# A change to a kernel

A Trainium2 kernel in Tile. Each change is traced through the code before it is run; then its result is given, and at the end why.

## The inputs

From the reference program:

~~~python
D_MODEL = 1024
BATCH = 1
SEQ = 1024
DEPTH = 2
EPS = 1e-6
GRID_W = 64
D_MIX = D_MODEL
HEAD_DIM = 64
ATT_HEADS = (D_MIX // 2) // HEAD_DIM
ATT_KV_HEADS = 2
ATT_GROUP = ATT_HEADS // ATT_KV_HEADS
ATT_WIDTH = ATT_HEADS * HEAD_DIM
KV_WIDTH = ATT_KV_HEADS * HEAD_DIM
ATT_SCALE = HEAD_DIM ** -0.5
Q_BLOCK = 128
ROPE_THETA = 10000.0
ROPE_AXIS_DIM = HEAD_DIM // 2
HGRN_WIDTH = D_MIX // 4
HGRN_DK = 64
HGRN_DV = 64
HGRN_HEADS = HGRN_WIDTH // HGRN_DV
HGRN_CHUNK = 16
CONV_WIDTH = D_MIX - ATT_WIDTH - HGRN_WIDTH
CONV_KERNEL = 31
CONV_PAD = (CONV_KERNEL - 1) // 2
D_FF = 4 * D_MODEL
IN_COLS = ATT_WIDTH + 2 * KV_WIDTH + 5 * HGRN_WIDTH + 2 * CONV_WIDTH
kernel_name = "hybrid_parallel_heads_encoder"
_drawn_inputs = setup_inputs
def setup_inputs(seed: int = 0) -> dict:
    key = jax.random.key(seed)
    ks = jax.random.split(key, 16)
    n = lambda k, shape: jax.random.normal(k, shape, jnp.float32)
    return {
        "x": n(ks[0], (BATCH, SEQ, D_MODEL)),
        "w_in": n(ks[1], (DEPTH, D_MODEL, IN_COLS)) * D_MODEL ** -0.5,
        "w_out": n(ks[2], (DEPTH, D_MIX, D_MODEL)) * D_MIX ** -0.5,
        "norm_mix": 1.0 + 0.05 * n(ks[3], (DEPTH, D_MODEL)),
        "norm_mlp": 1.0 + 0.05 * n(ks[4], (DEPTH, D_MODEL)),
        "q_norm": 1.0 + 0.05 * n(ks[5], (DEPTH, HEAD_DIM)),
        "k_norm": 1.0 + 0.05 * n(ks[6], (DEPTH, HEAD_DIM)),
        "hgrn_lb_fwd": 0.5 * n(ks[7], (DEPTH, HGRN_WIDTH)),
        "hgrn_lb_bwd": 0.5 * n(ks[8], (DEPTH, HGRN_WIDTH)),
        "hgrn_norm": 1.0 + 0.05 * n(ks[9], (DEPTH, HGRN_WIDTH)),
        "conv_w": n(ks[10], (DEPTH, CONV_KERNEL, CONV_WIDTH)) * CONV_KERNEL ** -0.5,
        "conv_b": 0.02 * n(ks[11], (DEPTH, CONV_WIDTH)),
        "conv_ln_g": 1.0 + 0.05 * n(ks[12], (DEPTH, CONV_WIDTH)),
        "conv_ln_b": 0.02 * n(ks[13], (DEPTH, CONV_WIDTH)),
        "w_mlp_in": n(ks[14], (DEPTH, D_MODEL, D_FF)) * D_MODEL ** -0.5,
        "w_mlp_out": n(ks[15], (DEPTH, D_FF, D_MODEL)) * D_FF ** -0.5,
    }
def setup_inputs(seed=0):
    import zlib
    import numpy as np
    out = dict(_drawn_inputs(seed))
    spreads = {}
    factors = {'q_norm': 8.0, 'k_norm': 8.0, 'hgrn_norm': 2.9, 'conv_b': 3.613, 'conv_ln_b': 7.071}
    for name, (base, spread) in spreads.items():
        noise = np.random.default_rng([zlib.crc32(name.encode()), seed]).standard_normal(out[name].shape)
        drawn = base * np.exp(spread * noise) if base else spread * noise
        out[name] = __import__('jax').numpy.asarray(drawn.astype(out[name].dtype))
    for name, factor in factors.items():
        out[name] = (out[name] * factor).astype(out[name].dtype)
    return out
~~~

## The kernel

This version passes the check below. Parts that the changes do not touch are left out, as marked.

~~~python
from contextlib import ExitStack
import numpy as np
import concourse.bass as bass
import concourse.tile as tile
from concourse import mybir
from concourse._compat import with_exitstack
F32 = mybir.dt.float32
F32R = mybir.dt.float32r
I32 = mybir.dt.int32
U8 = mybir.dt.uint8
AF = mybir.ActivationFunctionType
ALU = mybir.AluOpType
AX = mybir.AxisListType
P = 128
L = 1024
DM = 1024
KT = DM // P
DFF = 4096
DEPTH = 2
ZT = 20
EPS = 1e-6
CK = 31
CPAD = 15
LEVELS = (2, 4, 8, 16, 32, 64)
NPAIR = DFF // P // 2
SG = 4
NAMES = ("M1", "M2", "M5", "M3", "M6", "M7", "M4")
ZORDER = (16, 18, 17, 19, 6, 10, 12, 14, 8, 5, 4, 0, 1, 2, 3, 7, 11, 13, 15, 9)
PAR = {}
_n = 0
for _name, _w in (
    ("nmix", 8), ("nmlp", 8), ("qn", 1), ("kn", 1), ("lbf", 2), ("lbb", 2), ("hn", 2),
    ("cw", 2 * CK), ("cb", 2), ("lg", 2), ("lb", 2),
):
    PAR[_name] = (_n, _w)
    _n += _w
NPAR = _n
@with_exitstack
def tile_hybrid_trunk(
    ctx: ExitStack,
    tc: tile.TileContext,
    xin: bass.AP,
# ... lines 43 to 51 left out
):
    nc = tc.nc
    cnt = [0]
    def nm(s):
        cnt[0] += 1
        return f"{s}_{cnt[0]}"
    class Pool:
        def __init__(self, name, side="left", space=None):
            self.st = ExitStack()
            kw = {} if space is None else {"space": space}
            if space is None:
                kw["side"] = side
            self.p = self.st.enter_context(tc.tile_pool(name=nm(name), bufs=1, **kw))
        def t(self, shape, tag, bufs=1, dt=F32):
            return self.p.tile(list(shape), dt, tag=tag, name=nm(tag), bufs=bufs)
        def close(self):
            self.st.close()
    dram = Pool("dram", space=bass.MemoryType.DRAM)
    psum = Pool("psum", space=bass.MemoryType.PSUM)
    cst = Pool("cst")
    wp = Pool("wp")
    sp_ = Pool("sp")
    for p in (dram, psum, cst, wp, sp_):
        ctx.callback(p.close)
    mixd = dram.t([4, P, L], "mixd")
    xd = dram.t([KT, P, L], "xd")
    qd = dram.t([4, P, L], "qd")
    kd = dram.t([P, L], "kd")
    gd = dram.t([2, P, L], "gd")
    xmd = dram.t([KT, P, L], "xmd")
    ad = dram.t([DFF // P // 2, 7, P, 512], "ad")
    def ps2():
        return psum.t([P, 2, 512], "S2", bufs=2)
    def psc():
        return psum.t([P, 512], "c", bufs=2)
    def pse():
        return psum.t([P, 512], "e", bufs=2)
    def tmp(shape=(P, L), dt=F32):
        return sp_.t(shape, "tmp", bufs=4, dt=dt)
    def x8(shape=(P, L), dt=F32):
        return sp_.t(shape, "x8", bufs=8, dt=dt)
    par = cst.t([P, DEPTH, NPAR], "par")
    cons = cst.t([P, 260], "cons")
    masks = cst.t([P, len(LEVELS), P], "masks", dt=U8)
    ident = cons[:, 0:128]
    hsel = cons[:, 128:130]
    ones = cons[:, 130:131]
    mean_w = cons[:, 131:132]
    same_head = cons[:, 132:260]
    def pv(l, name, i=0, w=1):
        o, n = PAR[name]
        return par[:, l, o + i : o + i + w]
    lbt = cst.t([P, DEPTH, 2, 2], "lbt")
    oml = cst.t([P, DEPTH, 2, 2], "oml")
    e_ = cst.t([P, DEPTH, 2, 2], "lbe")
    m_ = cst.t([P, 2, 2], "lbm")
    def lower_bounds():
# ... lines 109 to 112 left out
        for l in range(DEPTH):
            nc.vector.tensor_tensor(e_[:, l], lbv[l], m_, op=ALU.subtract)
        nc.scalar.activation(e_, e_, AF.Exp)
        nc.vector.tensor_tensor(m_, e_[:, 0], e_[:, 1], op=ALU.add)
        nc.vector.reciprocal(m_, m_)
        for l in range(DEPTH):
            nc.vector.tensor_tensor(e_[:, l], e_[:, l], m_, op=ALU.mult)
        nc.vector.tensor_tensor(lbt[:, 0], e_[:, 0], e_[:, 0], op=ALU.subtract)
        nc.vector.tensor_tensor(m_, e_[:, 0], e_[:, 1], op=ALU.add)
        nc.vector.tensor_tensor(lbt[:, 1], m_, e_[:, 0], op=ALU.subtract)
        nc.vector.tensor_scalar(oml, lbt, -1.0, 1.0, op0=ALU.mult, op1=ALU.add)
    def rstd(src, n, scale):
        a = cst.t([P, 16], "nwa", bufs=2)[:, :n]
        y = cst.t([P, 16], "nwy", bufs=3)[:, :n]
        t = cst.t([P, 16], "nwt", bufs=2)[:, :n]
        nc.vector.tensor_scalar(a, src, scale, EPS, op0=ALU.mult, op1=ALU.add)
        nc.vector.tensor_scalar(y.bitcast(I32), a.bitcast(I32), -0.5, 1597463007.0, op0=ALU.mult, op1=ALU.add)
        for _ in range(3):
            nc.vector.scalar_tensor_tensor(t, y, -0.5, y, op0=ALU.mult, op1=ALU.mult)
            nc.vector.tensor_tensor(t, t, a, op=ALU.mult)
            nc.vector.scalar_tensor_tensor(y, t, 1.5, y, op0=ALU.add, op1=ALU.mult)
        return y
    def tok_sums(dst, src, rhs):
        n = rhs.shape[1]
        for tt in range(8):
            nc.tensor.matmul(
                dst[:, tt * n : (tt + 1) * n], src[:, tt * P : (tt + 1) * P], rhs, start=True, stop=True
            )
    def widen(compact, heads):
        w = tmp((P, 8, heads, P // heads))
        nc.scalar.activation(
            w,
            compact.rearrange("p (a b) -> p a b", b=heads).unsqueeze(3).to_broadcast([P, 8, heads, P // heads]),
            AF.Copy,
        )
        return w.rearrange("p a b c -> p a (b c)")
    def flip(w, half):
        b = pse()
        for q in range(4):
            nc.tensor.transpose(b[:, q * P : (q + 1) * P], w[:, half * 4 + q], ident)
        return b
# ... lines 154 to 157 left out
    def wnext(ahead=2):
        wahead(ahead + 1)
        return wready.pop(0)
    def wahead(n):
        while wsrc and len(wready) < n:
            wready.append(wtile(*wsrc.pop(0)))
    def wtile(src, eng):
        raw = wp.t([P, 1024], "raw", bufs=2)
        nc.sync.dma_start(raw, src)
        hi = wp.t([P, 1024], "whi", bufs=3, dt=F32R)
        lo = wp.t([P, 1024], "wlo", bufs=3, dt=F32R)
        nc.scalar.activation(hi, raw, AF.Copy)
        eng.tensor_tensor(lo, raw, hi.bitcast(F32), op=ALU.subtract)
        return hi, lo
    def split(x, hi, lo, g=None, eng=nc.vector):
        if g is None:
            nc.scalar.activation(hi, x, AF.Copy)
            eng.tensor_tensor(lo, x, hi.bitcast(F32), op=ALU.subtract)
        else:
            nc.scalar.activation(hi, x, AF.Copy, scale=g)
            nc.vector.scalar_tensor_tensor(lo, x, g, hi.bitcast(F32), op0=ALU.mult, op1=ALU.subtract)
    def dense(*a):
        drain(dense_steps(*a))
    def dense_steps(zp, whi, wlo, xs, order=range(KT)):
        order = list(order)
        for k in order:
# ... lines 184 to 193 left out
    def norm_stats(ssq):
        sp = pse()
        tok_sums(sp, ssq, ones)
        rc = cst.t([P, 8], "Rc", bufs=2)
        nc.vector.tensor_copy(rc, rstd(sp[:, 0:8], 8, 1.0 / DM))
        w = widen(rc, 1)
        rb = sp_.t([P, L], "Rb")
        for h in range(2):
            nc.scalar.activation(rb[:, h * 512 : (h + 1) * 512], flip(w, h), AF.Copy)
        return rc, rb
    class Norm:
        def __init__(self, gain, ssq=None):
            self.xs, self.gain, self.order, self.sums = [None] * KT, gain, [], 0
            self.ssq = tmp() if ssq is None else ssq
        def add(self, k, x, sq=True):
            xh = xsp.t([P, L], "xs", bufs=16, dt=F32R)
            xl = xsp.t([P, L], "xs", bufs=16, dt=F32R)
            split(x, xh, xl, self.gain(k))
            self.xs[k] = (xh, xl)
            self.order.append(k)
            if sq:
                self.square(x)
        def square(self, x, eng=nc.gpsimd):
            if self.sums == 0:
                nc.scalar.activation(self.ssq, x, AF.Square)
            else:
                sq = tmp()
                nc.scalar.activation(sq, x, AF.Square)
                eng.tensor_tensor(self.ssq, self.ssq, sq, op=ALU.add)
            self.sums += 1
        def done(self):
            self.rc, self.rb = norm_stats(self.ssq)
            return self.rc, self.rb
        def sum_rows(self):
            all_ones = tmp((P, P))
            nc.gpsimd.memset(all_ones, 1.0)
            for half in halves(self.ssq):
                s = pse()
                nc.tensor.matmul(s, all_ones, half, start=True, stop=True)
                nc.scalar.activation(half, s, AF.Copy)
            return self.ssq
    def halves(t):
        return t[:, 0:512], t[:, 512:1024]
    def drain(gen):
        for _ in gen:
            pass
# ... lines 240 to 247 left out
        norm.add(k, xk[k], sq=False)
# ... lines 249 to 251 left out
    for l in range(DEPTH):
        src_d = xin if l == 0 else xd
        xs = norm.xs
        hg = Pool("hg", side="right")
        zcols = list(ZORDER)
        def norm_now(got=[]):
            if not got:
                got.append(norm.done())
            return got[0]
        def zsteps(col, then):
            assert zcols.pop(0) == col
            whi, wlo = wnext()
            if col == ZORDER[2]:
                zp = [psc(), psc()]
            else:
                zp = ps2()
            yield from dense_steps(zp, whi, wlo, xs, norm.order)
            then(zp if type(zp) is list else zp.rearrange("p a b -> p (a b)"))
            yield
        def ztile(col):
            got = []
            drain(zsteps(col, got.append))
            return got[0]
        def evac(zp, dst):
            rb = norm_now()[1]
            if type(zp) is list:
                for o, z, b in zip(halves(dst), zp, halves(rb)):
                    nc.vector.tensor_tensor(o, z, b, op=ALU.mult)
            else:
                nc.vector.tensor_tensor(dst, zp, rb, op=ALU.mult)
# ... lines 282 to 313 left out
        def conv_all():
            yield from conv(0)
            yield from conv(1)
            yield from conv_tail(ys)
# ... lines 318 to 353 left out
        class Hgrn:
            def __init__(self, ls, mid=lambda: None):
                self.ls = ls
                X = self.X = hg.t([P, 4, L], "X")
                T = self.T = hg.t([P, 2, L], "T")
# ... lines 359 to 424 left out
            def scores(self, lev):
                X = self.X
# ... lines 427 to 457 left out
            def core(self):
# ... lines 459 to 491 left out
                for d in range(2):
                    U = pse()
# ... lines 494 to 564 left out
        def rope(x):
            sh = tmp()
            nc.vector.stream_shuffle(sh, x, swap)
            nc.gpsimd.tensor_tensor(x, x, ropeC, op=ALU.mult)
            nc.vector.tensor_tensor(sh, sh, ropeS, op=ALU.mult)
            nc.vector.tensor_tensor(x, x, sh, op=ALU.add)
        VS = []
        def vpart(zp):
            v = tmp()
            evac(zp, v)
            yield
            VS[:] = [x8((P, 8, P), dt=F32R) for _ in range(2)]
            for hf in range(2):
# ... lines 578 to 582 left out
                for g in range(2):
# ... lines 584 to 588 left out
                    )
        def kpart(zp):
            kz = tmp()
            evac(zp, kz)
# ... lines 593 to 606 left out
        nqc = cst.t([P, 4, 16], "nqc")
        def qpart(zp, j):
            qz = tmp()
            sq = tmp()
# ... lines 611 to 626 left out
        def qkv():
            rest = []
            def start(part):
                rest.append(part)
                next(part)
            for col, part in [(5, vpart), (4, kpart)] + [(j, lambda zp, j=j: qpart(zp, j)) for j in range(4)]:
                for k, _ in enumerate(zsteps(col, lambda zp: start(part(zp)))):
                    if k == 2 and rest:
                        drain(rest.pop(0))
                    yield
            drain(rest.pop(0))
# ... lines 638 to 644 left out
        KH, KL = [], []
        def keys(g):
            kk = tmp()
            nc.sync.dma_start(kk[0:64], kd[64 * g : 64 * g + 64])
            nc.sync.dma_start(kk[64:128], kd[64 * g : 64 * g + 64])
            kh = x8(dt=F32R)
            kl = x8(dt=F32R)
            split(kk, kh, kl)
            KH.append(kh)
            KL.append(kl)
        units = [(h, half, qt) for h in range(8) for half in range(2) for qt in range(4)]
        QSs, Ps, PTs, mrs = {}, {}, {}, {}
        def att_query(hf):
# ... lines 658 to 664 left out
            QS = ap_.t([P, 512], "QS", bufs=2, dt=F32R) if QS is None else QS.bitcast(F32R)
# ... lines 666 to 669 left out
        def att_scores(u):
            h, half, qt = units[u]
            j, hh, g = h // 2, h % 2, h // 4
            S = ps2()
            qs = QSs[u // 4][:, qt * P : (qt + 1) * P]
            for kk, first in ((KH[g], True), (KL[g], False)):
                for hb in range(2):
                    nc.tensor.matmul(
                        S[:, hb, :], qs, kk[:, hb * 512 : (hb + 1) * 512], start=first, stop=not first
                    )
            mx = cst.t([P, 4], "mx", bufs=4)
            ci = (half * 4 + qt) * 2 + hh
            if u == 0:
                Pt = x8((P, 2, 512))
            elif u == 1:
                Pt = hg.t([P, 2, 512], "m4", bufs=5)
            else:
                Pt = ap_.t([P, 2, 512], "P", bufs=3)
            nc.vector.tensor_scalar(
                Pt, S, nqc[:, j, ci : ci + 1], 3.0e38, op0=ALU.mult, op1=ALU.min, accum_out=mx[:, 1:2]
            )
            nc.scalar.activation(Pt, Pt, AF.Exp, bias=mx[:, 1:2], scale=-1.0, accum_out=mx[:, 2:3])
            nc.vector.reciprocal(mx[:, 3:4], mx[:, 2:3])
            nc.gpsimd.tensor_scalar(Pt, Pt, mx[:, 3:4], 0.0, op0=ALU.mult, op1=ALU.add)
            Ps[u] = Pt
        att_query(0)
# ... lines 696 to 698 left out
        drain(cg)
        xsp.close()
        ap_ = Pool("att")
        keys(1)
        def att_flip(u, hb):
# ... lines 704 to 709 left out
            for q in range(4):
                nc.tensor.transpose(t[:, q * P : (q + 1) * P], Pt[:, hb, q * P : (q + 1) * P], ident)
            hi = ph[:, :, (u % 2) * P : (u % 2 + 1) * P]
            lo = pl[:, :, (u % 2) * P : (u % 2 + 1) * P]
            src = t.rearrange("p (a b) -> p a b", a=4)
            nc.scalar.activation(hi, src, AF.Copy)
            nc.vector.tensor_tensor(lo, src, hi.bitcast(F32), op=ALU.subtract)
        PVs = {}
        def att_values(pr, hb):
            h, half, _ = units[pr * 2]
            j, hh, g = h // 2, h % 2, h // 4
            if j not in mrs:
                mrs[j] = x8()
            if pr % 2 == 0 and hb == 0:
                PVs[0] = pse()
            pvp = PVs[0]
            cs = slice((pr % 2) * 256, (pr % 2) * 256 + 256)
            n = 0
            for kb in range(4):
                for pt in PTs[(pr, hb)]:
                    nc.tensor.matmul(
                        pvp[:, cs], VS[g][:, hb * 4 + kb, :], pt[:, kb, :],
                        start=hb == 0 and n == 0, stop=hb == 1 and n == 7,
                    )
                    n += 1
            if pr % 2 == 1 and hb == 1:
                rows = slice(64 * hh, 64 * hh + 64)
                ot = tmp((P, 2, 512))
                nc.scalar.activation(ot[rows, 0], pvp[64:128], AF.Copy)
                nc.scalar.activation(ot[rows, 1], pvp[0:64], AF.Copy)
                nc.gpsimd.tensor_tensor(
                    mrs[j][rows, half * 512 : half * 512 + 512], ot[rows, 0], ot[rows, 1], op=ALU.add
                )
        mixs = [None] * KT
        def mix_split(k, raw, pool, tag, bufs, eng=nc.vector):
            mh = pool.t([P, L], tag, bufs=bufs, dt=F32R)
            ml = pool.t([P, L], tag, bufs=bufs, dt=F32R)
            split(raw, mh, ml, eng=eng)
            mixs[k] = (mh, ml)
        NU = len(units)
        mxp = None
        todo = [6, 7, 4, 5]
        for u in range(NU):
            if u % 4 == 0 and u + 4 < NU:
                att_query(u // 4 + 1)
            if u + 2 < NU:
# ... lines 756 to 759 left out
            att_flip(u, 1)
            if gen is not None and u % 2 == 0:
                try:
                    next(gen)
                except StopIteration:
                    gen = None
                    hg.close()
                    mxp = Pool("mx", side="right")
            if mxp is not None:
                if todo:
                    k = todo.pop(0)
                    mr = tmp()
                    nc.sync.dma_start(mr, mixd[(k - 4) % 4])
                    mix_split(k, mr, mxp, "mx", 14)
                for j in (0, 1):
                    if u >= 16 * j + 18 and mixs[j] is None:
                        mix_split(j, mrs[j], mxp, "mx", 14)
        att_values(NU // 2 - 1, 0)
        att_values(NU // 2 - 1, 1)
        ap_.close()
        xsp = Pool("xs")
        mix_split(2, mrs[2], mxp, "mx", 14)
        mix_split(3, mrs[3], xsp, "xs", 16)
        xT = []
        norm = Norm(lambda k: None, sp_.t([P, L], "Rb"))
        for j in range(KT):
            xt = tmp()
            nc.sync.dma_start(xt, src_d[j])
            whi, wlo = wnext(min(2, KT - 1 - j))
            zp = ps2()
            dense(zp, whi, wlo, mixs, (6, 7, 4, 5, 0, 1, 2, 3))
            nc.vector.tensor_tensor(xt, xt, zp.rearrange("p a b -> p (a b)"), op=ALU.add)
            nc.sync.dma_start(xmd[j], xt)
            if j < KT - 1:
                norm.square(xt)
            xT.append(x8())
            nc.scalar.activation(xT[j], xt, AF.Copy, scale=pv(l, "nmlp", j))
        mxp.close()
        mtp = Pool("mt", side="right")
        xs = norm.xs
        last_l = l == DEPTH - 1
        def m_t():
            return mtp.t([P, L], "m", bufs=14)
        def b_t():
            return xsp.t([P, L], "xs", bufs=16)
        def ordered(e, i):
            if chain is not None:
                if e in chain:
                    tc.add_manual_dep(i.ins, chain[e].name, mybir.DependencyInfo(
                        mybir.DependencyClass.NoSync, mybir.DependencyReason.DATA), reason="order")
                chain[e] = i.ins
        def parts(src, box):
            hi, lo = halves(box.bitcast(F32R))
            if type(src) is tuple:
                s = tmp((P, 512))
                ordered("p", nc.gpsimd.tensor_tensor(s, *src, op=ALU.add))
                src = s
            ordered("a", nc.scalar.activation(hi, src, AF.Copy))
            ordered("v", nc.vector.tensor_tensor(lo, src, hi.bitcast(F32), op=ALU.subtract))
            return hi, lo
        chain = {}
        def add(dst, a, b):
            nc.gpsimd.tensor_tensor(dst, a, b, op=ALU.add)
        def sub(dst, a, b):
            ordered("p", nc.gpsimd.tensor_tensor(dst, a, b, op=ALU.subtract))
        PASSES = ((0, 0), (0, 1), (1, 0))
        def store_half(p, name, t):
            nc.sync.dma_start(ad[p, NAMES.index(name)], t)
        PASSES = ((0, 0), (0, 1), (1, 0))
        def store_halves(p, names, t):
            for n, h in zip(names, halves(t)):
                nc.sync.dma_start(ad[p, NAMES.index(n)], h)
        def side(p, o, c, d):
            (b11, b12), (b21, b22) = halves(o[0]), halves(o[1])
            (t1, t2), (t3, t4) = halves(c), halves(d)
            nc.sync.dma_start(ad[p, NAMES.index("M1")], b11)
            store_halves(p, ("M2", "M3"), o[1])
            nc.gpsimd.tensor_tensor(t1, b12, b11, op=ALU.subtract)
            nc.gpsimd.tensor_tensor(t2, b22, t1, op=ALU.subtract)
            store_halves(p, ("M5", "M6"), c)
            nc.gpsimd.tensor_tensor(t4, b21, t2, op=ALU.subtract)
            nc.gpsimd.tensor_tensor(t3, b22, b12, op=ALU.subtract)
            store_halves(p, ("M7", "M4"), d)
        R4 = range(4)
        def unit(kh, n, kt):
            return xT[4 * kh + kt][:, n * 512 : (n + 1) * 512]
        BC, B = {}, {}
        def x_parts(name):
            if name == "M1":
                B[1] = [unit(0, 0, kt) for kt in R4]
                BC[name] = [parts(B[1][kt], b_t()) for kt in R4]
                B[2] = [unit(0, 1, kt) for kt in R4]
            elif name == "M2":
                B[3] = [unit(1, 0, kt) for kt in R4]
                BC[name] = [parts(B[3][kt], b_t()) for kt in R4]
                B[4] = [unit(1, 1, kt) for kt in R4]
            elif name == "M5":
                BC[name] = []
                for kt in R4:
                    nc.vector.tensor_tensor(B[1][kt], B[2][kt], B[1][kt], op=ALU.subtract)
                    BC[name].append(parts(B[1][kt], b_t()))
            elif name == "M3":
                BC[name] = [parts(B[4][kt], m_t()) for kt in R4]
            elif name == "M6":
                for kt in R4:
                    sub(B[2][kt], B[4][kt], B[2][kt])
                    nc.vector.tensor_tensor(B[4][kt], B[4][kt], B[1][kt], op=ALU.subtract)
                BC[name] = [parts(B[4][kt], m_t()) for kt in R4]
            elif name == "M4":
                for kt in R4:
                    sub(B[3][kt], B[3][kt], B[4][kt])
                BC[name] = [parts(B[3][kt], m_t()) for kt in R4]
            else:
                BC[name] = [parts(B[2][kt], m_t() if kt < 2 else b_t()) for kt in R4]
        def w_split(name, a11, a12, a21, a22, box):
            if name == "M3":
                sub(a12, a12, a11)
            src = {"M1": a11, "M2": a12, "M5": (a21, a22), "M6": a11, "M3": a12, "M4": a22, "M7": a21}[name]
            both = parts(src, box)
            if name == "M5":
                sub(a21, a11, a21)
                sub(a11, a22, a21)
            return both
        wflip = [0]
        def w_box():
            wflip[0] += 1
            return wp.t([P, 1024], "whi" if wflip[0] % 2 else "wlo", bufs=3)
        raws, WC = {}, {}
        def load_pair(p):
            raws[p] = []
            for i in range(2):
                t = wp.t([P, 1024], "raw", bufs=2) if p % 2 == 0 else b_t()
                nc.sync.dma_start(t, w1[l, 2 * p + i])
                raws[p].append(t)
        def spare(p, first=False):
            return tmp() if p % 2 == 0 or p == 1 and first else x8()
        def w_parts(p, name):
            (a11, a12), (a21, a22) = halves(raws[p][0]), halves(raws[p][1])
            WC[p, name] = w_split(name, a11, a12, a21, a22, w_box())
        st = {}
        def scaled(eng, dst, src, h):
            eng.tensor_tensor(dst, src, r2[:, h * 512 : (h + 1) * 512], op=ALU.mult)
        def product(p, name):
            d = st.setdefault(p, {})
            if name in ("M1", "M5"):
                d["P" if name == "M1" else "R"] = psc() if name == "M1" else pse()
            elif name == "M2":
                d["Q"], d["S"] = (lambda t: (t[:, 0, :], t[:, 1, :]))(ps2())
            bank = d[{"M1": "P", "M6": "P", "M7": "P", "M2": "Q", "M4": "S", "M5": "R", "M3": "R"}[name]]
            w = WC.pop((p, name))
            n = 0
            for kt in R4:
                for i, j in PASSES:
                    nc.tensor.matmul(
                        bank, w[i][:, kt * P : (kt + 1) * P], BC[name][kt][j],
                        start=n == 0 and name not in ("M6", "M7", "M3"), stop=n == 11,
                        skip_group_check=True,
                    )
                    n += 1
            def join(m, h, a, b):
                o = d["o"][m][:, h * 512 : (h + 1) * 512]
                nc.vector.tensor_tensor(o, a, b, op=ALU.add)
                nc.scalar.activation(o, o, AF.Relu)
                nc.scalar.activation(o, o, AF.Square)
                if p >= NPAIR - SG:
                    scaled(nc.vector, o, o, h)
                return o
            if name == "M1":
                d["m1"], d["r5"] = halves(spare(p, True))
                nc.scalar.activation(d["m1"], bank, AF.Copy)
            elif name == "M2":
                d["o"] = [spare(p), spare(p)]
                store_half(p, "M1", join(0, 0, bank, d["m1"]))
            elif name == "M5":
                nc.scalar.activation(d["r5"], bank, AF.Copy)
            elif name == "M3":
                nc.scalar.activation(d["m1"], bank, AF.Copy)
            elif name == "M6":
                b11, b12 = halves(d["o"][0])
                join(0, 1, bank, d["m1"])
                d["t"] = halves(x8()) + halves(x8())
                nc.vector.tensor_tensor(d["t"][0], b12, b11, op=ALU.subtract)
                store_half(p, "M5", d["t"][0])
            elif name == "M7":
                t1, t2, t3, t4 = d["t"]
                nc.scalar.activation(d["m1"], bank, AF.Copy)
                b12, b22 = d["o"][0][:, 512:1024], join(1, 1, bank, d["r5"])
                b21 = join(1, 0, d["S"], d["m1"])
                store_half(p, "M3", b22)
                store_half(p, "M2", b21)
                nc.vector.tensor_tensor(t2, b22, t1, op=ALU.subtract)
                nc.gpsimd.tensor_tensor(t3, b22, b12, op=ALU.subtract)
                nc.gpsimd.tensor_tensor(t4, b21, t2, op=ALU.subtract)
                for n, t in (("M6", t2), ("M7", t3), ("M4", t4)):
                    store_half(p, n, t)
        ORDER = ("M1", "M5", "M2", "M3", "M6", "M4", "M7")
        seq = [(p, n) for n in ORDER for p in range(2)] + [(p, n) for p in range(2, NPAIR) for n in ORDER]
        WT, AS, CB = {}, {}, {}
        def load2(sg, i):
            for q in range(SG):
                t = m_t() if i == 1 else x8() if sg > 0 else b_t() if q > 1 else wp.t([P, 1024], "raw", bufs=2)
                nc.sync.dma_start(t, w2[l, 2 * (sg * SG + q) + i])
                WT[q, i] = t
        def load_a(sg, name):
            for h in range(2):
                t = b_t() if sg == 0 and name == "M1" else m_t()
                q = sg * SG + 2 * h
                nc.sync.dma_start(
                    t.rearrange("p (q t) -> p q t", q=2),
                    ad[q : q + 2, NAMES.index(name)].rearrange("q p t -> p q t"),
                )
                yield from halves(t)
        NG = NPAIR // SG
        def parts2(sg, name, q):
            if q == 0 and sg > 0 and name in ("M1", "M2"):
                load2(sg, 0 if name == "M1" else 1)
            if q == 0:
                for n in (name, NAMES[(NAMES.index(name) + 1) % 7]):
                    g = sg + (n == "M1" and name == "M4")
                    if (g, n) not in AS and g < NG:
                        AS[g, n] = list(load_a(g, n))
            a11, a21 = halves(WT[q, 0])
            if name != "M1":
                a12, a22 = halves(WT[q, 1])
            else:
                a12, a22 = None, None
            if q < 2 or q == 2 and (name not in ("M2", "M7") or sg == NG - 1):
                boxes = b_t(), b_t()
            elif q == 2:
                boxes = tmp(), tmp()
            else:
                boxes = wp.t([P, 1024], "whi", bufs=3), wp.t([P, 1024], "wlo", bufs=3)
            CB[sg, name, q] = (
                w_split(name, a11, a12, a21, a22, boxes[0]), parts(AS[sg, name][q], boxes[1])
            )
        AHEAD = 4
        nload, nsplit = 0, 0
        for k, (p, name) in enumerate(seq):
            while nload < NPAIR and nload <= max(1, p + 1):
                load_pair(nload)
                nload += 1
            while nsplit < len(seq) and nsplit <= k + AHEAD:
                if seq[nsplit][1] not in BC:
                    x_parts(seq[nsplit][1])
                w_parts(*seq[nsplit])
                nsplit += 1
            product(p, name)
            if k == 14 - AHEAD:
                chain = None
            if k == 1:
                norm.square(xt)
            if k == 18:
                r2 = norm.sum_rows()
            if 40 <= k < 48:
                sl = r2[:, (k - 40) * P : (k - 39) * P]
                nc.vector.tensor_scalar(sl, sl, 1.0 / DM, EPS, op0=ALU.mult, op1=ALU.add)
                nc.vector.reciprocal(sl, sl)
            if k == len(seq) - 10:
                load2(0, 0)
                AS[0, "M1"] = list(load_a(0, "M1"))
            if k == len(seq) - 4:
                chain = {}
                for q in R4:
                    parts2(0, "M1", q)
            if k == len(seq) - 3:
                load2(0, 1)
        if not last_l:
            norm = Norm(lambda k: pv(l + 1, "nmix", k))
        acc = {}
        def quad(m, h, dt):
            return acc[m, dt][:, h * 512 : (h + 1) * 512]
        def residual(m, h):
            for i in range(2):
                t = m_t()
                k = 4 * m + 2 * i
                nc.sync.dma_start(
                    t.rearrange("p (q t) -> p q t", q=2),
                    xmd[k : k + 2, :, h * 512 : (h + 1) * 512].rearrange("q p t -> p q t"),
                )
                yield from halves(t)
        stages = [(sg, n) for sg in range(DFF // P // 2 // SG) for n in NAMES]
        bank = {}
        TARGET = {
            "M1": ((0, 0),), "M2": ((0, 0),), "M6": ((0, 1),), "M4": ((1, 0),), "M7": ((1, 0), (1, 1)),
            "M5": ((1, 1),), "M3": ((0, 1),),
        }
        LAST = {"M2": (0, 0), "M6": (0, 1), "M7": (1, 1), "M4": (1, 0)}
        FETCH = {"M1": (0, 0), "M3": (0, 1), "M6": (1, 1), "M7": (1, 0)}
        nparts, seen, res = 4, set(), {}
        for k, (sg, name) in enumerate(stages):
            final = sg == stages[-1][0]
            if sg == NG - 2 and name in FETCH:
                res[FETCH[name]] = list(residual(*FETCH[name]))
            if name == "M1":
                two = [ps2(), ps2()]
                bank["P"] = [two[dt % 2][:, dt // 2, :] for dt in R4]
            elif name in ("M2", "M4", "M5"):
                bank["Q"] = [psc() if dt % 2 else pse() for dt in R4]
            banks = bank["P" if name in ("M1", "M6", "M7") else "Q"]
            if final and name == "M4":
                wahead(2)
            for dt in R4:
                while nparts < min(4 * len(stages), 4 * k + dt + 8):
                    parts2(*stages[nparts // 4], nparts % 4)
                    nparts += 1
                n = 0
                for q in range(SG):
                    w, a = CB[sg, name, q]
                    for i, j in PASSES:
                        nc.tensor.matmul(
                            banks[dt], w[i][:, dt * P : (dt + 1) * P], a[j],
                            start=n == 0 and name not in ("M6", "M7", "M3"), stop=n == 3 * SG - 1,
                            skip_group_check=True,
                        )
                        n += 1
                for m, h in TARGET[name]:
                    if (m, dt) not in acc:
                        acc[m, dt] = x8() if m == 0 else m_t()
                    sl, src = quad(m, h, dt), banks[dt]
                    if (m, h, dt) not in seen:
                        seen.add((m, h, dt))
                        nc.scalar.activation(sl, src, AF.Copy)
                        continue
                    with tc.high_priority():
                        nc.vector.tensor_tensor(sl, sl, src, op=ALU.add)
                    if sg == NG - 2 and LAST.get(name) == (m, h):
                        scaled(nc.gpsimd, sl, sl, h)
                        add(sl, sl, res[m, h][dt])
                if final and last_l and name == "M7":
                    nc.sync.dma_start(out[4 + dt, :, 512:1024], quad(1, 1, dt))
                if final and name in ("M6", "M4"):
                    j = dt + (4 if name == "M4" else 0)
                    if last_l:
                        cols = slice(0, 1024 if name == "M6" else 512)
                        nc.sync.dma_start(out[j, :, cols], acc[j // 4, dt][:, cols])
                    else:
                        norm.add(j, acc[j // 4, dt])
                        nc.sync.dma_start(xd[j], acc[j // 4, dt])
        mtp.close()
    xsp.close()
def host_layout(inputs):
    f = lambda n: np.asarray(inputs[n])
    c = np.ascontiguousarray
    x = c(f("x").reshape(L, DM).T).reshape(KT, P, L)
    w_in = c(f("w_in").reshape(DEPTH, KT, P, ZT, P).transpose(0, 3, 2, 1, 4)).reshape(DEPTH, ZT, P, DM)
    w_out = c(f("w_out").reshape(DEPTH, KT, P, KT, P).transpose(0, 3, 2, 1, 4)).reshape(DEPTH, KT, P, DM)
    w1 = c(f("w_mlp_in").reshape(DEPTH, KT, P, DFF // P, P).transpose(0, 3, 2, 1, 4)).reshape(DEPTH, DFF // P, P, DM)
    w2 = c(f("w_mlp_out").reshape(DEPTH, DFF // P, P, DM))
    par = np.zeros((P, DEPTH, NPAR), np.float32)
    def put(name, a):
        o, w = PAR[name]
        par[:, :, o : o + w] = a.reshape(P, DEPTH, w)
    tiles = lambda n, k: f(n).reshape(DEPTH, k, P).transpose(2, 0, 1)
    put("nmix", tiles("norm_mix", 8))
    put("nmlp", tiles("norm_mlp", 8))
    for n, s in (("qn", "q_norm"), ("kn", "k_norm")):
        put(n, np.concatenate([f(s), f(s)], axis=1).T)
    put("lbf", tiles("hgrn_lb_fwd", 2))
    put("lbb", tiles("hgrn_lb_bwd", 2))
    put("hn", tiles("hgrn_norm", 2))
    put("cw", f("conv_w").reshape(DEPTH, CK, 2, P).transpose(3, 0, 2, 1))
    put("cb", tiles("conv_b", 2))
    put("lg", tiles("conv_ln_g", 2))
    put("lb", tiles("conv_ln_b", 2))
    cons = np.zeros((P, 260), np.float32)
    cons[:, 0:128] = np.eye(P)
    cons[0:64, 128] = 1.0
    cons[64:128, 129] = 1.0
    cons[:, 130] = 1.0
    cons[:, 131] = 1.0 / 256
    cons[0:64, 132:196] = 1.0
    cons[64:128, 196:260] = 1.0
    inv = (np.float32(10000.0) ** (-np.arange(0, 32, 2, dtype=np.float32) / np.float32(32))).astype(np.float32)
    t = np.arange(L)
    rope = np.zeros((2, P, L), np.float32)
    for ax, pos in ((0, t // 64), (1, t % 64)):
        ang = (inv[:, None] * pos[None, :].astype(np.float32)).astype(np.float32)
        cs, sn = np.cos(ang.astype(np.float64)), np.sin(ang.astype(np.float64))
        for hd in range(2):
            b = hd * 64 + ax * 32
            rope[0, b : b + 16], rope[0, b + 16 : b + 32] = cs, cs
            rope[1, b : b + 16], rope[1, b + 16 : b + 32] = -sn, sn
    i = np.arange(P)
    masks = np.zeros((P, len(LEVELS), P), np.float32)
    for n, s in enumerate(LEVELS):
        same = (i[:, None] // (2 * s)) == (i[None, :] // (2 * s))
        diff = (i[:, None] // s) != (i[None, :] // s)
        masks[:, n] = same & diff
    return {
        "x_t": x, "w_in_t": w_in, "w_out_t": w_out, "w1_t": w1, "w2_t": w2,
        "par_t": par, "cons_t": cons, "rope_t": rope, "masks_t": masks,
    }
def kernel(**inputs):
    import concourse.bacc as _bacc
    from concourse.bass_utils import run_bass_kernel_spmd as _run
    nc = _bacc.Bacc("TRN2", target_bir_lowering=False, num_devices=1)
    arrays = host_layout(inputs)
    args = [
        nc.dram_tensor(n, a.shape, mybir.dt.from_np(a.dtype), kind="ExternalInput").ap()
        for n, a in arrays.items()
    ]
    o = nc.dram_tensor("out_t", (KT, P, L), F32, kind="ExternalOutput").ap()
    with tile.TileContext(nc) as tc:
        tile_hybrid_trunk(tc, *args, o)
    r = _run(nc, [arrays], core_ids=[0])
    got = np.asarray(r.results[0]["out_t"]).reshape(DM, L)
    return np.ascontiguousarray(got.T).reshape(1, L, DM)
~~~

## The check

Each version is built for the chip and then run in the instruction-level simulator with its race detector on. The run must end, and the outputs must be finite and agree with the reference within bounds. A version can fail by a data race, a semaphore race, a deadlock, NaN or inf, wrong values, a read of memory that it has not written, or a refusal by the build. The simulator fills memory that was never written with NaN and refuses most reads of bytes that still belong to an earlier tile. Tile gives a tile its slot at its first write; tiles of one tag take their slots in the order in which the code first writes them, while other ready work may be reordered; a deadlock over slots is found when the kernel is built.

## Change 1, to the kernel above

~~~diff
--- before.py
+++ after.py
@@ -1,4 +1,4 @@
-from contextlib import ExitStack
+from contextlib import ExitStack, nullcontext
 import numpy as np
 import concourse.bass as bass
 import concourse.tile as tile
@@ -24,7 +24,7 @@
 LEVELS = (2, 4, 8, 16, 32, 64)
 NPAIR = DFF // P // 2
 SG = 4
-NAMES = ("M1", "M2", "M5", "M3", "M6", "M7", "M4")
+NAMES = ("M1", "M2", "M5", "M6", "M3", "M7", "M4")
 ZORDER = (16, 18, 17, 19, 6, 10, 12, 14, 8, 5, 4, 0, 1, 2, 3, 7, 11, 13, 15, 9)
 PAR = {}
 _n = 0
@@ -783,19 +783,18 @@
         xT = []
         norm = Norm(lambda k: None, sp_.t([P, L], "Rb"))
         for j in range(KT):
-            xt = tmp()
+            xt = x8() if j < KT - 1 else tmp()
             nc.sync.dma_start(xt, src_d[j])
             whi, wlo = wnext(min(2, KT - 1 - j))
             zp = ps2()
             dense(zp, whi, wlo, mixs, (6, 7, 4, 5, 0, 1, 2, 3))
-            nc.vector.tensor_tensor(xt, xt, zp.rearrange("p a b -> p (a b)"), op=ALU.add)
-            nc.sync.dma_start(xmd[j], xt)
             if j < KT - 1:
+                nc.vector.tensor_tensor(xt, xt, zp.rearrange("p a b -> p (a b)"), op=ALU.add)
+                nc.sync.dma_start(xmd[j], xt)
                 norm.square(xt)
-            xT.append(x8())
-            nc.scalar.activation(xT[j], xt, AF.Copy, scale=pv(l, "nmlp", j))
-        mxp.close()
-        mtp = Pool("mt", side="right")
+                nc.scalar.activation(xt, xt, AF.Copy, scale=pv(l, "nmlp", j))
+                xT.append(xt)
+        xT.append(x8())
         xs = norm.xs
         last_l = l == DEPTH - 1
         def m_t():
@@ -822,24 +821,9 @@
             nc.gpsimd.tensor_tensor(dst, a, b, op=ALU.add)
         def sub(dst, a, b):
             ordered("p", nc.gpsimd.tensor_tensor(dst, a, b, op=ALU.subtract))
-        PASSES = ((0, 0), (0, 1), (1, 0))
         def store_half(p, name, t):
             nc.sync.dma_start(ad[p, NAMES.index(name)], t)
         PASSES = ((0, 0), (0, 1), (1, 0))
-        def store_halves(p, names, t):
-            for n, h in zip(names, halves(t)):
-                nc.sync.dma_start(ad[p, NAMES.index(n)], h)
-        def side(p, o, c, d):
-            (b11, b12), (b21, b22) = halves(o[0]), halves(o[1])
-            (t1, t2), (t3, t4) = halves(c), halves(d)
-            nc.sync.dma_start(ad[p, NAMES.index("M1")], b11)
-            store_halves(p, ("M2", "M3"), o[1])
-            nc.gpsimd.tensor_tensor(t1, b12, b11, op=ALU.subtract)
-            nc.gpsimd.tensor_tensor(t2, b22, t1, op=ALU.subtract)
-            store_halves(p, ("M5", "M6"), c)
-            nc.gpsimd.tensor_tensor(t4, b21, t2, op=ALU.subtract)
-            nc.gpsimd.tensor_tensor(t3, b22, b12, op=ALU.subtract)
-            store_halves(p, ("M7", "M4"), d)
         R4 = range(4)
         def unit(kh, n, kt):
             return xT[4 * kh + kt][:, n * 512 : (n + 1) * 512]
@@ -924,36 +908,38 @@
                 if p >= NPAIR - SG:
                     scaled(nc.vector, o, o, h)
                 return o
-            if name == "M1":
-                d["m1"], d["r5"] = halves(spare(p, True))
-                nc.scalar.activation(d["m1"], bank, AF.Copy)
-            elif name == "M2":
-                d["o"] = [spare(p), spare(p)]
-                store_half(p, "M1", join(0, 0, bank, d["m1"]))
-            elif name == "M5":
-                nc.scalar.activation(d["r5"], bank, AF.Copy)
-            elif name == "M3":
-                nc.scalar.activation(d["m1"], bank, AF.Copy)
-            elif name == "M6":
-                b11, b12 = halves(d["o"][0])
-                join(0, 1, bank, d["m1"])
-                d["t"] = halves(x8()) + halves(x8())
-                nc.vector.tensor_tensor(d["t"][0], b12, b11, op=ALU.subtract)
-                store_half(p, "M5", d["t"][0])
-            elif name == "M7":
-                t1, t2, t3, t4 = d["t"]
-                nc.scalar.activation(d["m1"], bank, AF.Copy)
-                b12, b22 = d["o"][0][:, 512:1024], join(1, 1, bank, d["r5"])
-                b21 = join(1, 0, d["S"], d["m1"])
-                store_half(p, "M3", b22)
-                store_half(p, "M2", b21)
-                nc.vector.tensor_tensor(t2, b22, t1, op=ALU.subtract)
-                nc.gpsimd.tensor_tensor(t3, b22, b12, op=ALU.subtract)
-                nc.gpsimd.tensor_tensor(t4, b21, t2, op=ALU.subtract)
-                for n, t in (("M6", t2), ("M7", t3), ("M4", t4)):
-                    store_half(p, n, t)
+            with tc.high_priority() if p == NPAIR - 1 else nullcontext():
+                if name == "M1":
+                    d["m1"], d["r5"] = halves(spare(p, True))
+                    nc.scalar.activation(d["m1"], bank, AF.Copy)
+                elif name == "M2":
+                    d["o"] = [spare(p), spare(p)]
+                    store_half(p, "M1", join(0, 0, bank, d["m1"]))
+                elif name == "M5":
+                    nc.scalar.activation(d["r5"], bank, AF.Copy)
+                elif name == "M3":
+                    nc.scalar.activation(d["m1"], bank, AF.Copy)
+                elif name == "M6":
+                    b11, b12 = halves(d["o"][0])
+                    join(0, 1, bank, d["m1"])
+                    d["t"] = halves(x8()) + halves(x8())
+                    nc.vector.tensor_tensor(d["t"][0], b12, b11, op=ALU.subtract)
+                    store_half(p, "M5", d["t"][0])
+                elif name == "M7":
+                    t1, t2, t3, t4 = d["t"]
+                    nc.scalar.activation(d["m1"], bank, AF.Copy)
+                    b12, b22 = d["o"][0][:, 512:1024], join(1, 1, bank, d["r5"])
+                    b21 = join(1, 0, d["S"], d["m1"])
+                    store_half(p, "M3", b22)
+                    store_half(p, "M2", b21)
+                    nc.vector.tensor_tensor(t2, b22, t1, op=ALU.subtract)
+                    nc.gpsimd.tensor_tensor(t3, b22, b12, op=ALU.subtract)
+                    nc.gpsimd.tensor_tensor(t4, b21, t2, op=ALU.subtract)
+                    for n, t in (("M6", t2), ("M7", t3), ("M4", t4)):
+                        store_half(p, n, t)
         ORDER = ("M1", "M5", "M2", "M3", "M6", "M4", "M7")
-        seq = [(p, n) for n in ORDER for p in range(2)] + [(p, n) for p in range(2, NPAIR) for n in ORDER]
+        seq = [(p, n) for n in ORDER[:5] for p in range(2)] + [(p, n) for p in range(2) for n in ORDER[5:]]
+        seq += [(p, n) for p in range(2, NPAIR) for n in ORDER]
         WT, AS, CB = {}, {}, {}
         def load2(sg, i):
             for q in range(SG):
@@ -962,7 +948,7 @@
                 WT[q, i] = t
         def load_a(sg, name):
             for h in range(2):
-                t = b_t() if sg == 0 and name == "M1" else m_t()
+                t = m_t() if sg > 0 or name not in ("M1", "M2") else b_t() if name == "M1" else tmp()
                 q = sg * SG + 2 * h
                 nc.sync.dma_start(
                     t.rearrange("p (q t) -> p q t", q=2),
@@ -983,7 +969,7 @@
                 a12, a22 = halves(WT[q, 1])
             else:
                 a12, a22 = None, None
-            if q < 2 or q == 2 and (name not in ("M2", "M7") or sg == NG - 1):
+            if q < 2 or q == 2 and (name not in ("M2", "M7") or sg in (0, NG - 1)):
                 boxes = b_t(), b_t()
             elif q == 2:
                 boxes = tmp(), tmp()
@@ -994,11 +980,20 @@
             )
         AHEAD = 4
         nload, nsplit = 0, 0
+        def last_tile():
+            ordered("v", nc.vector.tensor_tensor(xt, xt, zp.rearrange("p a b -> p (a b)"), op=ALU.add))
+            ordered("a", nc.scalar.activation(xT[7], xt, AF.Copy, scale=pv(l, "nmlp", 7)))
+            nc.sync.dma_start(xmd[7], xt)
+            mxp.close()
+            return Pool("mt", side="right")
+        mtp = None
         for k, (p, name) in enumerate(seq):
             while nload < NPAIR and nload <= max(1, p + 1):
                 load_pair(nload)
                 nload += 1
             while nsplit < len(seq) and nsplit <= k + AHEAD:
+                if nsplit == 4:
+                    mtp = last_tile()
                 if seq[nsplit][1] not in BC:
                     x_parts(seq[nsplit][1])
                 w_parts(*seq[nsplit])
@@ -1006,7 +1001,7 @@
             product(p, name)
             if k == 14 - AHEAD:
                 chain = None
-            if k == 1:
+            if k == 2:
                 norm.square(xt)
             if k == 18:
                 r2 = norm.sum_rows()
@@ -1023,6 +1018,7 @@
                     parts2(0, "M1", q)
             if k == len(seq) - 3:
                 load2(0, 1)
+                AS[0, "M2"] = list(load_a(0, "M2"))
         if not last_l:
             norm = Norm(lambda k: pv(l + 1, "nmix", k))
         acc = {}
@@ -1043,8 +1039,8 @@
             "M1": ((0, 0),), "M2": ((0, 0),), "M6": ((0, 1),), "M4": ((1, 0),), "M7": ((1, 0), (1, 1)),
             "M5": ((1, 1),), "M3": ((0, 1),),
         }
-        LAST = {"M2": (0, 0), "M6": (0, 1), "M7": (1, 1), "M4": (1, 0)}
-        FETCH = {"M1": (0, 0), "M3": (0, 1), "M6": (1, 1), "M7": (1, 0)}
+        LAST = {"M2": (0, 0), "M3": (0, 1), "M7": (1, 1), "M4": (1, 0)}
+        FETCH = {"M1": (0, 0), "M6": (0, 1), "M3": (1, 1), "M7": (1, 0)}
         nparts, seen, res = 4, set(), {}
         for k, (sg, name) in enumerate(stages):
             final = sg == stages[-1][0]
@@ -1052,26 +1048,13 @@
                 res[FETCH[name]] = list(residual(*FETCH[name]))
             if name == "M1":
                 two = [ps2(), ps2()]
-                bank["P"] = [two[dt % 2][:, dt // 2, :] for dt in R4]
+                bank["P"] = [two[dt // 2][:, dt % 2, :] for dt in R4]
             elif name in ("M2", "M4", "M5"):
                 bank["Q"] = [psc() if dt % 2 else pse() for dt in R4]
             banks = bank["P" if name in ("M1", "M6", "M7") else "Q"]
             if final and name == "M4":
                 wahead(2)
-            for dt in R4:
-                while nparts < min(4 * len(stages), 4 * k + dt + 8):
-                    parts2(*stages[nparts // 4], nparts % 4)
-                    nparts += 1
-                n = 0
-                for q in range(SG):
-                    w, a = CB[sg, name, q]
-                    for i, j in PASSES:
-                        nc.tensor.matmul(
-                            banks[dt], w[i][:, dt * P : (dt + 1) * P], a[j],
-                            start=n == 0 and name not in ("M6", "M7", "M3"), stop=n == 3 * SG - 1,
-                            skip_group_check=True,
-                        )
-                        n += 1
+            def collect(name, dt):
                 for m, h in TARGET[name]:
                     if (m, dt) not in acc:
                         acc[m, dt] = x8() if m == 0 else m_t()
@@ -1087,14 +1070,34 @@
                         add(sl, sl, res[m, h][dt])
                 if final and last_l and name == "M7":
                     nc.sync.dma_start(out[4 + dt, :, 512:1024], quad(1, 1, dt))
-                if final and name in ("M6", "M4"):
+                if final and name in ("M3", "M4"):
                     j = dt + (4 if name == "M4" else 0)
                     if last_l:
-                        cols = slice(0, 1024 if name == "M6" else 512)
+                        cols = slice(0, 1024 if name == "M3" else 512)
                         nc.sync.dma_start(out[j, :, cols], acc[j // 4, dt][:, cols])
                     else:
                         norm.add(j, acc[j // 4, dt])
                         nc.sync.dma_start(xd[j], acc[j // 4, dt])
+            for dt in R4:
+                while nparts < min(4 * len(stages), 4 * k + dt + 8):
+                    parts2(*stages[nparts // 4], nparts % 4)
+                    nparts += 1
+                n = 0
+                for q in range(SG):
+                    w, a = CB[sg, name, q]
+                    for i, j in PASSES:
+                        nc.tensor.matmul(
+                            banks[dt], w[i][:, dt * P : (dt + 1) * P], a[j],
+                            start=n == 0 and name not in ("M6", "M7", "M3"), stop=n == 3 * SG - 1,
+                            skip_group_check=True,
+                        )
+                        n += 1
+                if name in ("M1", "M6", "M7"):
+                    if dt % 2:
+                        collect(name, dt - 1)
+                        collect(name, dt)
+                else:
+                    collect(name, dt)
         mtp.close()
     xsp.close()
 def host_layout(inputs):
~~~

### Trace

1. The diff, hunk by hunk.
- Import of `nullcontext`.
- `NAMES` swaps M3 and M6. This alters the plane index in `ad` and the phase-2 stage order.
- Output projection: `xt` for j=0..6 moves from `tmp` to `x8` and is scaled in place. Tile 7 stays in `tmp`, with its add, store and scaling postponed. `mxp.close()` and the `mt` pool move as well.
- Dead helpers `side` and `store_halves` are removed.
- Evacuation in `product` gets high priority for p=15.
- `seq`: pairs 0 and 1 run M4, M7 per pair.
- `load_a(0,"M2")` goes to `tmp`. Boxes for q=2 of sg 0 go to `b_t`.
- `last_tile()` runs at `nsplit == 4`. The square moves to k==2. An extra `AS[0, "M2"]` load appears.
- `LAST` and `FETCH` are renamed. P banks are paired by `dt // 2`. `collect` is split out.

2. Does swapping M6 and M3 break the in-place weights? In `w_split`, M5 makes a21 = a11−a21, then a11 = a22−a21. M6 reads a11. M3 does `sub(a12, a12, a11)`, which writes a12 only and reads the a11 left by M5. Neither touches what the other reads, so both orders give the same operands. M2 reads a12 earlier, before M3 changes it.

3. Activation planes: store and load both go through `NAMES.index(name)`, so the index permutation is consistent.

4. PSUM groups in phase 2. M1 starts P, M2 starts Q, M5 takes a new Q, M6 adds to P (M1+M6), M3 adds to Q (M5+M3), M7 adds to P, M4 takes a new Q. `bank["Q"]` is replaced only at M2, M4 and M5, so M3 still finds M5's banks with M6 in between. The sums delivered to `TARGET` are unchanged: (0,1) receives M6 then M3.

5. `LAST` must name the final writer in sg NG-2. For (0,1) that is now M3, and the new table says so. (1,1) ends with M7 and (1,0) with M4. `FETCH` loads (0,1) at M6, one stage before M3 uses it, and (1,1) at M3, before M7. In the final group, M3 triggers `out[j]` for all 1024 columns: (0,0) closed at M2 and (0,1) at this M3. The M4 branch writes columns 0:512, and M7 has written 512:1024.

6. Paired `collect`. With P in `two[dt // 2][:, dt % 2, :]`, each tile holds two 2 KiB banks. dt=0 and 1 multiply into tile 0, then both are read; dt=2 and 3 use tile 1. Each accumulation group has its own bank, so a `start` in bank 1 clears no bits of bank 0: the Trainium skill's PSUM page limits the clear to the bank and quadrants written. M6 writes after the M1 reads by tracked dependency. `collect` is called at once, so `sg`, `final` and `banks` hold the current values.

7. Is `xT[7]` read before it is written? Indices 0..3 of `seq` are M1, M1, M5, M5. `x_parts("M1")` and `("M5")` use `unit(0, ...)`, that is `xT[0..3]`. Index 4 is M2, which takes `unit(1, ...)` = `xT[4..7]`; `mtp = last_tile()` runs just before that `x_parts`. At k=0 the loop reaches nsplit 4, so the write is emitted first. `zp` and `xt` still name the j=7 tiles, since nothing in that scope rebinds them. `m_t()` is first called for M3 at nsplit 6, when `mtp` is set.

8. In-place scaling for j<7: the add writes `xt`, the `xmd[j]` store and the square read it, then `activation(xt, xt, ...)` writes. Tile orders that write behind both readers. Tile 7's raw sum stays in `xt`, with the scaled copy in `xT[7]`, so `norm.square(xt)` at k=2 reads the unscaled value.

9. Slots of `x8`: seven projections plus `xT[7]` make eight. VS and the keys are last read in attention, and `mrs[2]`, `mrs[3]` are split before the loop, so nothing earlier waits on these tiles. Next come two `o` tiles of pair 1 (k=5), two `t` tiles at k=8 and two at k=9. The M4 split frees `xT[4..7]`, the M7 split `xT[0..3]`. `x_parts("M4")` at nsplit 10 and M7 at nsplit 11 sit in the ordered chain behind box 9 and box 10, which need only products 3 and 4. Neither of those needs a new `x8`, so no cycle forms.

10. Does the chain lock against `last_tile`? Its vector add follows the splits of indices 0..3. Those need weight boxes freed by dense j=5, 6, 7, emitted earlier, and `xs` slots: 2 for mix 3, 2 raws, 4 for M1, 4 for M5, 12 of 16. M2 then takes four more, reaching 16. Product 4 needs an S2 slot from `zp`, which the add frees; the add never waits on product 4.

11. Slots of `tmp`: xt7, two M5 sums, spare 0, spare 1, the square, then two `o` of pair 0. After the M5 sums and xt7 release, four remain live. The M5 sum of pair 2 (index 15) is emitted at k=11, before product (0,M7) that frees slots; M7's split at index 11 precedes it.

12. The extra load: at k=108 `parts2(0,"M1",0)` already loads (0,"M2") into two `tmp`, and k=109 loads it again into two more. The first pair is never read and releases after its DMA. Pair 14 is done by k=104, pair 15 uses `x8`, and M5's sums can take the first pair's slots. It is wasteful, yet the content is the same.

13. `b_t` in sg 0: WT 2, M1 boxes 6, M2 boxes 6, 14 of 16 once AS M1 is split. M5's later boxes wait for M1's matmuls, which do not wait on them.

14. Priority for p=15 changes order only among ready work; tag order stays. Left-out bodies such as `dense_steps` are not judged.

15. No fault follows. The riskiest new access is the late `xT[7]`, closed by `if nsplit == 4: mtp = last_tile()`; second is the x8 chain of step 9. The forecast is a pass.

Verdict before the run: it passes the check (chance of passing: 85 in 100).

### Result

The version passed the check. It also gave the right result on a Trainium2 chip.

## Why change 1 passed

A near version deadlocked:

~~~text
DeadlockException: Deadlock detected!
Tile tmp_1013_5783 (needed by I-5784, InstActivation from kernel.py::221) is waiting for a slot of tag 'tmp' of pool 'sp_5' (bufs=4); all of that tag's slots are held by tmp_1011_5777, tmp_963_5526, tmp_991_5669, tmp_996_5691.
Tile m_1303_8111 (needed by I-8112, InstDMACopy from kernel.py::947) is waiting for a slot of tag 'm' of pool 'mt_984' (bufs=14); all of that tag's slots are held by m_1000_5702, m_1005_5749, m_1006_5752, m_1007_5755, m_1008_5758, m_1018_5812, m_1019_5815, m_1020_5818, m_1021_5821, m_1023_5840, m_1024_5843, m_997_5693, m_998_5696, m_999_5699.
[cut]
~~~

From that version to this one:

~~~diff
--- before.py
+++ after.py
@@ -1002,5 +1002,5 @@
             if k == 14 - AHEAD:
                 chain = None
-            if k == 4:
+            if k == 2:
                 norm.square(xt)
             if k == 18:
~~~

Likely riskiest: the four `tmp` slots around the last projection tile. `xt` for j=7 sits in a `tmp` tile and must stay until `norm.square(xt)` has read it. That square writes its own `tmp`. Products 0 and 1 first write one spare each (`spare(p, True)`). So when the square runs after k==2, the claims still standing are `xt`, spare 0, spare 1 and the square: four, and the two M5 sums have been released by their splits. The square ends, both it and `xt` free their slots, and product 4 can first write `d["o"][0]`.

The near version ran the square after k==4, behind product 4. Then `xt`, two spares and `d["o"][0]` fill all four slots. The message agrees: `tmp_1013_5783`, needed by an InstActivation, waits while `tmp_1011_5777`, `tmp_963_5526`, `tmp_991_5669`, `tmp_996_5691` hold the tag. Likely these are `o[0]`, `xt` and the two spares. `xt` frees only after the square, and the others only after later products; the second line, about `m`, is likely a consequence.

The rule is from the check's text: a slot is given at first write, in code order within a tag. `if k == 2:` keeps it satisfied; the chip run also gave the right result.

The trace in hindsight. The forecast was right, but step 11, which counted `tmp`, never asked that `xt` stays held until the square has its own slot.

Step 9, "two `t` tiles at k=8 and two at k=9": one is first written at each; the `t3`, `t4` tiles are first written at k=11 and k=13. Likewise "two `o` tiles of pair 1 (k=5)": only `o[0]` there, `o[1]` at k=13.

Step 10, "Product 4 needs an S2 slot from `zp`": S2 has two slots; `zp` holds one, and j=6's is the other. In the same step, "freed by dense j=5, 6, 7" is one too many: the boxes of indices 0..3 take two `whi` and two `wlo` slots, which j=5 and j=6 free.

Step 11, "then two `o` of pair 0": `o[1]` is first written at k=11, after pair 2's M5 sum. Its "four remain live" is also miscounted: of the eight tiles listed, five remain once the M5 sums and `xt` release, and four only when the square's tile has gone too.

The pass settles the doubts on the chain, `x8` and `b_t`. No step was decided by left-out lines.

To carry over. When a late read keeps a tile of a tag alive and the reader also first-writes a tile of that tag, count the slots claimed by first writes placed ahead of it in code order: the reader's own tile must still fit.
